# A change to a kernel

A Trainium2 kernel in raw Bass. Each change is traced through the code before it is run; then its result is given, and at the end why.

## The inputs

From the reference program:

~~~python
D_MODEL = 1024
BATCH = 1
SEQ = 512
DEPTH = 2
EPS = 1e-6
GRID_W = 64
D_MIX = D_MODEL
HEAD_DIM = 64
ATT_HEADS = (D_MIX // 2) // HEAD_DIM
ATT_KV_HEADS = 2
ATT_GROUP = ATT_HEADS // ATT_KV_HEADS
ATT_WIDTH = ATT_HEADS * HEAD_DIM
KV_WIDTH = ATT_KV_HEADS * HEAD_DIM
ATT_SCALE = HEAD_DIM ** -0.5
Q_BLOCK = 128
ROPE_THETA = 10000.0
ROPE_AXIS_DIM = HEAD_DIM // 2
HGRN_WIDTH = D_MIX // 4
HGRN_DK = 64
HGRN_DV = 64
HGRN_HEADS = HGRN_WIDTH // HGRN_DV
HGRN_CHUNK = 16
CONV_WIDTH = D_MIX - ATT_WIDTH - HGRN_WIDTH
CONV_KERNEL = 31
CONV_PAD = (CONV_KERNEL - 1) // 2
D_FF = 4 * D_MODEL
IN_COLS = ATT_WIDTH + 2 * KV_WIDTH + 5 * HGRN_WIDTH + 2 * CONV_WIDTH
ROT_DIM = HEAD_DIM // 4
ROPE_THETA_2 = 500000.0
NORM_EPS = 1e-6
NEG_INF = -1e30
NSA_HEADS = 8
NSA_GROUPS = 2
NSA_HPG = NSA_HEADS // NSA_GROUPS
CMP_LEN = 32
CMP_STRIDE = 16
CMP_HIDDEN = 256
SLC_LEN = 64
SLC_TOPN = 8
WINDOW = 256
SB_HEADS = 8
GLA_HEADS = 4
GLA_DK = 64
GLA_DV = 128
GLA_RANK = 16
GLA_TAU = 16.0
def setup_inputs(seed=0):
    out = dict(first_inputs(seed))
    for name, value in second_inputs(seed + 1).items():
        if name != "x":
            out[name + "_2"] = value
    return out
def setup_inputs(seed=0):
    import zlib
    import numpy as np
    out = dict(_drawn_inputs(seed))
    spreads = {}
    factors = {'q_norm': 8.0,
     'k_norm': 8.0,
     'conv_b': 3.014,
     'conv_ln_b': 5.975,
     'norm_mix_2': 4.705,
     'b_gate_2': 8.0,
     'nsa_cmp_pos_k_2': 8.0,
     'nsa_cmp_pos_v_2': 17.612,
     'nsa_cmp_wk1_2': 3.882,
     'nsa_cmp_wk2_2': 3.671,
     'gla_b_alpha_2': 4.363,
     'gla_norm_2': 8.0,
     'fox_b_f_2': 46.613,
     'norm_ff_2': 3.64,
     'norm_final_2': 7.995}
    for name, (base, spread) in spreads.items():
        noise = np.random.default_rng([zlib.crc32(name.encode()), seed]).standard_normal(out[name].shape)
        drawn = base * np.exp(spread * noise) if base else spread * noise
        out[name] = jnp.asarray(drawn.astype(out[name].dtype))
    for name, factor in factors.items():
        out[name] = (out[name] * factor).astype(out[name].dtype)
    return out
~~~

## The kernel

This version passes the check below. Parts that the changes do not touch are left out, as marked.

~~~python
from contextlib import ExitStack
import numpy as np
import concourse.bass as bass
from concourse import mybir
F32 = mybir.dt.float32
F32R = mybir.dt.float32r
BF16 = mybir.dt.bfloat16
I32 = mybir.dt.int32
U8 = mybir.dt.uint8
ALU = mybir.AluOpType
ACT = mybir.ActivationFunctionType
AX_X = mybir.AxisListType.X
P = 128
T = 512
NT = T // P
D = 1024
NK = D // P
DEPTH = 2
HD = 64
EPS = 1e-6
UNIT = 1024
WB = 3
FF = 4 * D
# ... lines 24 to 27 left out
FB = FF // D
# ... lines 29 to 46 left out
for _name, _n in (("norm_mix", 8), ("norm_ff", 8), ("b_gate", 32), ("pe_k", 16), ("pe_v", 16), ("b_alpha", 2),
                  ("gla_norm", 1), ("fox_b", 1), ("final", 8)):
# ... lines 49 to 55 stand in the diff
GROUPS2 = [("nsa_in", [(8, 1)] * 11), ("stick_in", [(8, 1)] * 12), ("mix0", MIX),
           ("gla_in", [(8, 1)] * 12), ("mix1", MIX), ("fox_in", [(8, 1)] * 12), ("mix2", MIX),
# ... lines 58 to 74 stand in the diff
    x_in, consts_in, masks_in, rope_in, cmpmask_in, freq_in = (
        given[n] for n in ("x", "consts", "masks", "rope", "cmpmask", "freq"))
    vec1_in, vec2_in, w1_in, w2_in, pos_in, cmpw_in, cmpw2_in, alpha_in = (
        given[n] for n in ("vec1", "vec2", "stream1", "stream2", "positions", "cmpw", "cmpw2", "alpha"))
    ctx = ExitStack()
    with ctx:
        used = {}
        def sb(name, shape, dt=F32, scope=ctx):
            used[name] = used.get(name, 0) + 1
            name = f"{name}_{used[name]}"
            tile = scope.enter_context(nc.sbuf_tensor(name, shape, dt))
            rest = (-(int(np.prod(shape[1:])) * BYTES[dt]) // 32 * 32) % ALIGN
            if rest:
                scope.enter_context(nc.sbuf_tensor(f"{name}_pad", [P, rest], U8))
            return tile
        sems = []
        def sem(name):
            s = ctx.enter_context(nc.semaphore(name))
# ... lines 93 to 100 stand in the diff
        w_lo = sb("w_lo", [P, WB, UNIT], F32R)
        C = sb("C", [P, len(CONSTS), P])
        ident, ones, pair_ones, rot1, rot2, neg_tri, neg_ones = (C[:, i, :] for i in range(7))
# ... lines 104 to 113 left out
        pair = sb("pair", [P, 2, T])
        yt = sb("yt", [P, 2, T])
# ... lines 116 to 119 left out
        B = [banks[:, i, :] for i in range(6)]
        dve_chain, act_chain = sem("dve_chain"), sem("act_chain")
        consts_loaded, masks_loaded, rope_loaded, pos_loaded = (sem("consts_loaded"), sem("masks_loaded"),
                                                                sem("rope_loaded"), sem("pos_loaded"))
        x_loaded = [sem(f"x_loaded{i}") for i in range(2)]
# ... lines 125 to 130 stand in the diff
        out_split, conv_split = sem("out_split"), sem("conv_split")
        x_scaled, h_split, mid_ready = sem("x_scaled"), sem("h_split"), sem("mid_ready")
        attention_sems = [[sem(f"{n}_{i}") for n in ("s_ready", "max_ready", "exp_done", "p_normed", "pt_turned", "pt_ready",
                                                     "pv_done", "o_free")] for i in range(2)]
        v_turned, v_ready, p_scaled = sem("v_turned"), sem("v_ready"), sem("p_scaled")
        softplus_ready, rate_ready, key_ready, decay_summed = (sem("softplus_ready"), sem("rate_ready"), sem("key_ready"),
                                                               sem("decay_summed"))
        gap_ready, decay_ready, terms_ready, level_scored, level_kept = (
            sem("gap_ready"), sem("decay_ready"), sem("terms_ready"), sem("level_scored"), sem("level_kept"))
# ... lines 140 to 156 left out
        def up(s, n=1):
            total[s.num] = total.get(s.num, 0) + n
            return s
        def since(s):
            return begin.get(s.num, 0)
        def new_layer():
            begin.update(total)
        pe, act, dve, pool, sp = nc.tensor, nc.scalar, nc.vector, nc.gpsimd, nc.sync
# ... lines 165 to 167 left out
        def split_hi(u):
# ... lines 169 to 180 stand in the diff
        def wait_lo(eng, u):
            mine = by_dve(u)
            eng.wait_ge(lo_split_dve if mine else lo_split, sum(by_dve(x) == mine for x in range(u + 1)))
        def split_lo_dve(u):
# ... lines 185 to 216 stand in the diff
                self.operands = operands or (lambda nk: (hH, hL))
                self.tiles = [(u, t, x[5] + t) for u, x in enumerate(UNITS) if (x[0], x[2]) == (layer, group)
                              for t in range(x[4])]
                self.first = self.tiles[0][2]
                self.k = 0
            def some(self, tile, ks, ready, opens, closes):
                u, t, n = self.tiles[tile]
                _, _, _, nk, ntile, _ = UNITS[u]
# ... lines 225 to 229 left out
                for j, k in enumerate(ks):
                    ready(k)
                    c = k * ntile * P + t * P
                    wh, wl = w_hi[:, u % WB, c:c + P], w_lo[:, u % WB, c:c + P]
# ... lines 234 to 238 left out
            def products(self, count=None, ready=None, sums=None):
                for _ in range(len(self.tiles) if count is None else min(count, len(self.tiles))):
                    self.part(NK, ready, sums)
                    ready = sums = None
            def part(self, count, ready=None, sums=None):
                if self.tiles:
                    u, t, n = self.tiles[0]
                    _, _, _, nk, ntile, _ = UNITS[u]
                    H, Lo = self.operands(nk)
                    if self.k == 0:
                        wait_lo(pe, u)
                        if n >= 2:
                            pe.wait_ge(acc_free[n % 2], n // 2)
                    for k in range(self.k, min(nk, self.k + count)):
                        if ready:
                            ready(k)
                        c = k * ntile * P + t * P
                        wh, wl = w_hi[:, u % WB, c:c + P], w_lo[:, u % WB, c:c + P]
                        pe.matmul(acc[n % 2][:, :], wh, H[:, k, :], start=(k == 0), stop=False)
                        pe.matmul(acc[n % 2][:, :], wl, H[:, k, :], start=False, stop=False)
                        last = pe.matmul(acc[n % 2][:, :], wh, Lo[:, k, :], start=False, stop=(k == nk - 1))
                        if sums:
                            sums(k)
                    self.k = k + 1
                    if self.k == nk:
                        last.then_inc(acc_ready[n % 2], 1)
                        self.tiles.pop(0)
                        self.k = 0
            def evacuate(self, take, count=None):
                for _ in range(len(self.tiles) if count is None else min(count, len(self.tiles))):
                    u, _, n = self.tiles.pop(0)
                    dve.wait_ge(acc_ready[n % 2], n // 2 + 1)
                    take(n - self.first, acc[n % 2], acc_free[n % 2], n // 2 + 1)
                    if u + 2 < len(UNITS) and by_dve(u + 2):
                        split_lo_dve(u + 2)
            def split_ahead(self, count=None):
                for _ in range(len(self.tiles) if count is None else min(count, len(self.tiles))):
                    u, t, _ = self.tiles.pop(0)
                    if t == UNITS[u][4] - 1:
                        split_hi(u + WB)
# ... lines 279 to 309 left out
        def sum_squares(r, sq):
            if r:
                pe.wait_ge(rstd_ready, r)
            pe.wait_ge(sq_added, (NK - 1) * (r + 1))
            pe.matmul(B[0][:, :], ones, sq[:, 0, :], start=True, stop=True).then_inc(sq_summed, 1)
        def out_pe(layer, early, late, ready, out_tiles=None):
# ... lines 316 to 322 left out
        def out_act(layer, gains, y, sq):
            ahead = Group(layer, "out")
            first = ahead.first
# ... lines 326 to 332 left out
        def add_and_scale(r, tiles, y, hi, lo, sq, scaled=True):
            for k in range(NK + 1):
                if k < NK:
                    tiles.evacuate(add_to_x, 1)
                if k:
                    if scaled:
                        scale_dve(r, y, hi, lo, k - 1)
                    if scaled or k < NK:
                        add_square(r, sq, k - 1)
        def out_dve(layer, y, hi, lo, sq):
            add_and_scale(2 * layer + 1, Group(layer, "out"), y, hi, lo, sq)
        def h_ready(r):
            return lambda k: pe.wait_ge(h_split, NK * r + k + 1)
# ... lines 346 to 375 stand in the diff
            def added(k):
                n = first + k
                ahead.split_ahead(1)
                act.wait_ge(acc_free[n % 2], n // 2 + 1)
            if last:
# ... lines 381 to 388 stand in the diff
                dve.wait_ge(free, value)
# ... lines 390 to 404 stand in the diff
                (self.s_ready, self.max_ready, self.exp_done, self.p_normed, self.pt_turned, self.pt_ready, self.pv_done,
# ... lines 406 to 611 left out
        def turn_pe(tiles, base, turn_banks=TURN_BANKS):
# ... lines 613 to 625 left out
        class Recurrence:
# ... lines 627 to 673 left out
            def dve(self, run, q, ks, both, other=None, take=None, side=None):
                dve.tensor_scalar(self.refs[:, run, 0:self.dirs, 0:NT - 1], self.BB[run][:, :, P:T:P], -1.0, None, ALU.mult)\
                    .then_inc(up(refs_ready), 1)
                for s in range(self.n + 2):
# ... lines 678 to 687 left out
                    if 1 <= s <= self.n:
                        d, h = self.steps[s - 1]
                        if h:
# ... lines 691 to 693 left out
                            KK, QQ = (self.QK[:, (s - 1) % 2, i, :] for i in range(2))
# ... lines 695 to 759 left out
            def pe(self, run, q, both, other=None, side=None):
                for s in range(self.n):
# ... lines 762 to 774 left out
                    QQ, KK = (self.QK[:, s % 2, 1, :], self.QK[:, s % 2, 0, :]) if h else (q, both)
# ... lines 776 to 872 left out
        def angles_dve(k):
            turn = 2 * np.pi
            parts = [6.28125]
# ... lines 876 to 908 left out
        def next_gains(layer):
            if layer == LAYERS - 1:
                return None
            at = V1["norm_mix"] if layer + 1 < DEPTH else V2["norm_mix"]
            return vecs[(layer + 1) % 2][:, at:at + NK]
        def first_layer(layer):
            vec = vecs[layer % 2]
            new_layer()
            scope = ExitStack()
            with scope:
# ... lines 919 to 929 stand in the diff
                terms = sb("terms", [P, 6, T], F32, scope)
                phases = {}
                with ExitStack() as s1:
                    phases["att"] = dict(P=sb("probs", [P, 3, 2, T], F32, s1), PT=sb("probsT", [P, 2, NT, T], F32, s1),
# ... lines 934 to 947 left out
                att = PairAttention(attention_sems[0], passes, A["P"], A["PT"], A["stat"], None, 0, take_output=split_pair,
                                    p_scaled=p_scaled)
# ... lines 950 to 955 left out
                def on_tensor():
# ... lines 957 to 1030 left out
                            last.then_inc(up(conv_var), 1)
# ... lines 1032 to 1038 stand in the diff
                        r, d = i // 2, i % 2
                        f, t = Z[:, forget_at[d] + r, :], 3 * (i % 2)
                        n = FIRST_TILE[layer, "first_in"] + 4 + i
# ... lines 1042 to 1116 left out
                    att.act(side=conv_act)
                    for j in range(2):
                        act.wait_ge(conv_pre, since(conv_pre) + j + 1)
                        act.activation(conv_s[:, j, :], conv_c[:, j, :], ACT.Sigmoid).then_inc(up(conv_gate), 1)
# ... lines 1121 to 1127 stand in the diff
                                                SCALE, None, ALU.mult))
                    dve.wait_ge(rstd_ready, 2 * layer + 1)
                    def to_Z(first):
                        def take(i, a, free, value):
                            dve.tensor_tensor(Z[:, first + i, :], a[:, :], rstd[:, :], ALU.mult).then_inc(up(free), 1)
# ... lines 1133 to 1211 left out
                    def conv_dve(slot):
# ... lines 1213 to 1231 left out
                        if slot == CONV_NORM + 4:
                            dve.wait_ge(conv_rstd, since(conv_rstd) + 1)
                            for j in range(2):
                                g, b = V1["ln_g"] + j, V1["ln_b"] + j
                                link(dve, dve.tensor_tensor(conv_c[:, j, :], conv_c[:, j, :], tmp[:, :], ALU.mult))
                                dve.tensor_scalar(conv_c[:, j, :], conv_c[:, j, :], vec[:, g:g + 1], vec[:, b:b + 1],
                                                  ALU.mult, ALU.add).then_inc(up(conv_pre), 1)
                    att.dve(side=conv_dve)
                    for j in range(2):
                        dve.wait_ge(conv_gate, since(conv_gate) + 3 + j)
                        link(dve, dve.tensor_tensor(conv_c[:, j, :], conv_c[:, j, :], conv_s[:, j, :], ALU.mult))
                        link(dve, dve.tensor_copy(hH[:, 6 + j, :], conv_c[:, j, :]))
                        dve.tensor_tensor(hL[:, 6 + j, :], conv_c[:, j, :], hH[:, 6 + j, :], ALU.subtract)\
# ... lines 1245 to 1251 stand in the diff
                on_scalar()
                on_vector()
        stacked, cmp_loaded, blocks_ready, hidden_ready, hidden_gelu, cmp_made, cmp_taken, cmp_turned = (
            sem(n) for n in ("stacked", "cmp_loaded", "blocks_ready", "hidden_ready", "hidden_gelu", "cmp_made",
                             "cmp_taken", "cmp_turned"))
        mask_loaded = sem("mask_loaded")
        cmp_scored, cmp_shifted, cmp_exped, cmp_normed, cmp_flat, cmp_kept = (
            sem(n) for n in ("cmp_scored", "cmp_shifted", "cmp_exped", "cmp_normed", "cmp_flat", "cmp_kept"))
# ... lines 1260 to 1264 left out
        out_scaled, out_turned, out_copied, out_squared, out_rstd, out_normed, out_normed_act = (
            sem(n) for n in ("out_scaled", "out_turned", "out_copied", "out_squared", "out_rstd", "out_normed",
                             "out_normed_act"))
        gate_opened_nsa, y_split = sem("gate_opened_nsa"), sem("y_split")
        def second_layer(layer):
            vec = vecs[layer % 2]
            new_layer()
            scope = ExitStack()
            with scope:
# ... lines 1274 to 1279 stand in the diff
                small = sb("small", [P, T], F32, scope)
# ... lines 1281 to 1286 stand in the diff
                    sig = sb("sig", [P, 4, T], F32, s1)
                with ExitStack() as s1:
                    stack = sb("stack", [P, 4, T], F32, s1)
                    blocks_sb = sb("cblocks", [P, 16, 62], F32, s1)
# ... lines 1291 to 1304 left out
                with ExitStack() as s1:
                    part = sb("sp_part_sb", [P, 2, 1280], F32, s1)
# ... lines 1307 to 1321 left out
                for t in range(4):
                    nsa.append([
                        dict(kind="causal", q=Z0[:, t, :], k=Z0[:, 6, :], gate=3 * t + 1,
                             v=lambda kt, a: turned0[7][:, kt, HD * a:HD * a + HD],
                             first=(cv[:, t % 2, :], probs_c[:, t // 2, :])),
# ... lines 1327 to 1421 left out
                def on_tensor():
# ... lines 1423 to 1579 left out
                    gated.products()
                    pe.wait_ge(v_ready, since(v_ready) + 14)
                    fox.pe(Group(layer, "gate3"))
# ... lines 1583 to 1589 stand in the diff
                def on_scalar():
                    rstd_act(2 * layer)
                    for kv in range(2):
                        act.dma_start(cw1[kv].rearrange("p j c -> p (j c)"),
                                      cmpw_in[layer - DEPTH, kv]).then_inc(up(cmp_loaded, 16), 16)
                        act.dma_start(cw2[kv].rearrange("p m c -> p (m c)"),
                                      cmpw2_in[layer - DEPTH, kv]).then_inc(up(cmp_loaded, 16), 16)
                    nsa_in = Group(layer, "nsa_in")
                    first = nsa_in.first
# ... lines 1599 to 1612 left out
                    def mix(branch, amid, behind):
                        ahead = Group(layer, f"mix{branch}")
# ... lines 1615 to 1715 left out
                    first = gate3.first
                    fox.act(gate3)
                    ahead = Group(layer, "mix3")
                    for n in range(NK):
                        col = V2["b_gate"] + 3 * NK + n
                        act.wait_ge(acc_free[(first + n) % 2], (first + n) // 2 + 1)
                        act.activation(Z0[:, n, :], Z0[:, n, :], ACT.Sigmoid, bias=vec[:, col:col + 1])\
                            .then_inc(up(gate_opened), 1)
# ... lines 1724 to 1730 stand in the diff
                    def take_to(tile, scaled=0):
                        def take(i, a, free, value):
                            if i < scaled:
                                ins = dve.scalar_tensor_tensor(tile(i), a[:, :], SCALE, rstd[:, :], ALU.mult, ALU.mult)
                            else:
                                ins = dve.tensor_tensor(tile(i), a[:, :], rstd[:, :], ALU.mult)
                            ins.then_inc(up(free), 1)
# ... lines 1738 to 1771 left out
                    for g in range(2):
                        for blk in range(2):
                            at = 256 * blk
# ... lines 1775 to 1808 left out
                        def take(t, a, free, value):
                            i, half = t % 4, t // 8
                            n, f = NK * branch + 4 * half + i, 4 * half + i
                            if t % 8 < 4:
                                if half:
                                    dve.wait_ge(branch_mixed, since(branch_mixed) + NK * branch + 4)
                                dve.tensor_tensor(sig[:, i, :], a[:, :], rstd[:, :], ALU.mult).then_inc(up(free), 1)
                                dve.wait_ge(free, value)
                                dve.drain().then_inc(up(gate_scaled), 1)
                                return
                            dve.wait_ge(gate_opened, since(gate_opened) + n + 1)
                            add_branch(branch, f, sig[:, i, :], a, free, value)
# ... lines 1821 to 1912 left out
                    for i in range(4):
# ... lines 1914 to 1919 left out
                        dve.tensor_tensor(yL[:, i, :], heads[i], yH[:, i, :], ALU.subtract).then_inc(up(y_split), 1)
                    mix(2)
                    fox.dve(Group(layer, "gate3"), take_to(to_Z0))
                    def take_last(i, a, free, value):
                        dve.wait_ge(gate_opened, since(gate_opened) + 3 * NK + i + 1)
                        add_branch(3, i, Z0[:, i, :], a, free, value)
                        dve.wait_ge(branch_mixed, since(branch_mixed) + 3 * NK + i + 1)
                        link(dve, dve.tensor_copy(hH[:, i, :], mixed[:, i, :]))
# ... lines 1928 to 1934 stand in the diff
# ... lines 1935 to 1939 left out
        for layer in range(DEPTH):
            first_layer(layer)
        for layer in range(DEPTH, LAYERS):
# ... lines 1943 to 1951 left out
    for name, half, width, n in (("rot1", 16, 32, HD), ("rot2", 8, 16, 16)):
# ... lines 1953 to 1984 left out
    return a.reshape(a.shape[0], -1, P).transpose(0, 2, 1)
# ... lines 1986 to 1992 stand in the diff
    return w.reshape(w.shape[0], w.shape[1], 2, 4, HD).transpose(0, 1, 3, 2, 4).reshape(w.shape)
def head_rows(w):
    return np.concatenate([head_order(w[:, 0:512].swapaxes(1, 2)).swapaxes(1, 2), w[:, 512:]], axis=1)
def stream1(w_in, w_out, up, down):
# ... lines 1997 to 2002 left out
def stream2(w_in, w_branch, w_out, up, down):
# ... lines 2004 to 2013 left out
    units = cut(np.concatenate([q, rest, small], axis=2)) + cut(sb_w) + mix(0)
    units += cut(np.concatenate([gla, gla_g], axis=2)) + mix(1) + cut(fox) + mix(2) + gate(3) + branch(3) + cut(w_out)
    return np.stack(units + mlp_units(up, down), axis=1)
def kernel(x, w_in, w_out, norm_mix, norm_mlp, q_norm, k_norm, hgrn_lb_fwd, hgrn_lb_bwd, hgrn_norm, conv_w, conv_b,
# ... lines 2018 to 2031 left out
    final = np.broadcast_to(a(norm_final_2)[None], (DEPTH, D))
# ... lines 2033 to 2053 left out
~~~

## The check

Each version is built for the chip and then run in the instruction-level simulator with its race detector on. The run must end, and the outputs must be finite and agree with the reference within bounds. A version can fail by a data race, a semaphore race, a deadlock, NaN or inf, wrong values, a read of memory that it has not written, or a refusal by the build. The simulator fills memory that was never written with NaN and refuses most reads of bytes that still belong to an earlier tile.

## Change 1, to the kernel above

~~~diff
--- before.py
+++ after.py
@@ -49,7 +49,22 @@
     V2[_name] = _at
     _at += _n
 NV2 = _at
-FF_GROUPS = [g for b in range(FB) for g in ((f"up{b}", [(8, 1)] * 8), (f"down{b}", [(8, 1)] * 8))]
+QUADS = 4
+HALVES = 2
+PRODUCTS = ("A11", "A12", "S1", "S4", "S2", "S3", "A22")
+LOW_ORDER = ("A11", "A12", "S1", "S2", "S4", "S3", "A22")
+X_SLOT = dict(A11=0, A12=1, S1=2, S4=3, S2=0, S3=1, A22=2)
+W_QUAD = dict(A11=0, A12=1, S1=0, S4=3, S2=0, S3=2, A22=1)
+W_SUM = dict(S1=0, S2=2, S3=4, A22=6)
+PRODUCT_BANK = dict(A11=0, A12=2, S1=4, S4=4, S2=0, S3=0, A22=0)
+OPENS = ("A11", "A12", "S1")
+PRODUCT_TO = dict(A11=(0, 0), A12=(0, 0), S1=(1, 1), S4=(0, 1), S2=(0, 1), S3=(1, 1), A22=(1, 0))
+TAKEN = ("A11", "S1", "A12", "S4", "S2", "S3", "A22")
+MULS = HALVES * len(PRODUCTS)
+def taken_after(name):
+    return HALVES * (TAKEN.index(name) + 1)
+FF_GROUPS = [g for b in range(FB - 1) for g in ((f"up{b}", [(8, 1)] * 8), (f"mul{b}", [(2, 0)] * MULS))]
+FF_GROUPS += [(f"up{FB - 1}", [(8, 1)] * 8), (f"down{FB - 1}", [(8, 1)] * 8)]
 GROUPS1 = [("first_in", [(8, 1)] * 12), ("late_in", [(8, 1)] * 8), ("out", [(8, 1)] * 8)] + FF_GROUPS
 ROTATED = (0, 1, 2, 3, 6, 8)
 MIX = ([(8, 1)] * 4 + [(4, 2)] * 2) * 2
@@ -58,17 +73,33 @@
            ("gate3", [(8, 1)] * 8), ("mix3", [(4, 2)] * 4), ("out", [(8, 1)] * 8)] + FF_GROUPS
 LAYERS = 2 * DEPTH
 def plan_units():
-    units, first_tile, n = [], {}, 0
+    units, first_tile, first_mul, quads_at, n = [], {}, {}, {}, 0
     for layer in range(LAYERS):
         j = 0
         for group, shapes in GROUPS1 if layer < DEPTH else GROUPS2:
             first_tile[layer, group] = n
+            if group.startswith("mul"):
+                b = int(group[3:])
+                first_mul[layer, b], quads_at[layer, b] = len(units), j
+                units += [(layer, -1, group, nk, ntile, n) for nk, ntile in shapes]
+                j += QUADS * HALVES
+                continue
             for nk, ntile in shapes:
                 units.append((layer, j, group, nk, ntile, n))
                 n += ntile
                 j += 1
-    return units, first_tile
-UNITS, FIRST_TILE = plan_units()
+    return units, first_tile, first_mul, quads_at
+UNITS, FIRST_TILE, FIRST_MUL, QUADS_AT = plan_units()
+def mul_of(u):
+    layer, _, group, _, _, _ = UNITS[u]
+    if not group.startswith("mul"):
+        return None
+    b = int(group[3:])
+    return layer * (FB - 1) + b, u - FIRST_MUL[layer, b]
+RANK = []
+for _u in range(len(UNITS)):
+    RANK.append((RANK[-1] if RANK else -1) + (mul_of(_u) is None))
+BY_RANK = [u for u in range(len(UNITS)) if mul_of(u) is None]
 def ranges(kind, qt):
     return {"full": (0, NT), "causal": (0, qt + 1), "window": (max(0, qt - 2), qt + 1), "fox": (0, qt + 1)}[kind]
 def program(nc, given, out):
@@ -93,8 +124,10 @@
             sems.append(s)
             return s
         xT = sb("xT", [P, NK, T])
-        hH = sb("hH", [P, NK, T], F32R)
-        hL = sb("hL", [P, NK, T], F32R)
+        with ExitStack() as s0:
+            hH = sb("hH", [P, NK, T], F32R, s0)
+            hL = sb("hL", [P, NK, T], F32R, s0)
+        quads = sb("quads", [P, QUADS, HALVES, UNIT])
         rstd = sb("rstd", [P, T])
         w_raw = sb("w_raw", [P, 2, UNIT])
         w_hi = sb("w_hi", [P, WB, UNIT], F32R)
@@ -125,6 +158,11 @@
         vec_loaded, stored, matrices_loaded = sem("vec_loaded"), sem("stored"), sem("matrices_loaded")
         w_loaded = [sem(f"w_loaded{i}") for i in range(2)]
         hi_split, lo_split, lo_split_dve = sem("hi_split"), sem("lo_split"), sem("lo_split_dve")
+        quad_loaded = [sem(f"quad_loaded{i}") for i in range(QUADS)]
+        w_summed, mul_used = sem("w_summed"), sem("mul_used")
+        mid_made, x_summed, x_high, x_low = sem("mid_made"), sem("x_summed"), sem("x_high"), sem("x_low")
+        product_ready, product_taken = sem("product_ready"), sem("product_taken")
+        rows_turned, rows_taken = sem("rows_turned"), sem("rows_taken")
         acc_ready = [sem(f"acc_ready{i}") for i in range(2)]
         acc_free = [sem(f"acc_free{i}") for i in range(2)]
         sq_ready, sq_added, sq_summed, rstd_ready = sem("sq_ready"), sem("sq_added"), sem("sq_summed"), sem("rstd_ready")
@@ -169,12 +207,28 @@
             if u >= len(UNITS):
                 return
             _, _, _, nk, ntile, _ = UNITS[u]
-            w = nk * ntile * P
-            act.wait_ge(w_loaded[u % 2], 16 * (u // 2 + 1))
+            if mul_of(u) is None:
+                w, at = nk * ntile * P, RANK[u]
+                act.wait_ge(w_loaded[at % 2], 16 * (at // 2 + 1))
+                raw = w_raw[:, at % 2, 0:w]
+            else:
+                w, (g, m) = UNIT, mul_of(u)
+                name, half = PRODUCTS[m // HALVES], m % HALVES
+                if name in W_SUM:
+                    act.wait_ge(w_summed, 4 * HALVES * g + W_SUM[name] + half + 1)
+                else:
+                    act.wait_ge(quad_loaded[W_QUAD[name]], 16 * HALVES * (g + 1))
+                raw = quads[:, W_QUAD[name], half, :]
             if u >= WB:
-                n = UNITS[u - WB][5] + UNITS[u - WB][4] - 1
-                act.wait_ge(acc_ready[n % 2], n // 2 + 1)
-            act.activation(w_hi[:, u % WB, 0:w], w_raw[:, u % 2, 0:w], ACT.Copy).then_inc(hi_split, 1)
+                before = mul_of(u - WB)
+                if before is None:
+                    n = UNITS[u - WB][5] + UNITS[u - WB][4] - 1
+                    act.wait_ge(acc_ready[n % 2], n // 2 + 1)
+                elif before[1] % HALVES == 0:
+                    act.wait_ge(mul_used, len(PRODUCTS) * before[0] + before[1] // HALVES + 1)
+                else:
+                    act.wait_ge(product_ready, MULS * before[0] + before[1] + 1)
+            act.activation(w_hi[:, u % WB, 0:w], raw, ACT.Copy).then_inc(hi_split, 1)
         def by_dve(u):
             layer, j, group, _, _, _ = UNITS[u]
             return layer < DEPTH and j >= 2 and group in ("first_in", "late_in")
@@ -185,32 +239,51 @@
             _, _, _, nk, ntile, _ = UNITS[u]
             w = nk * ntile * P
             dve.wait_ge(hi_split, u + 1)
-            dve.tensor_tensor(w_lo[:, u % WB, 0:w], w_raw[:, u % 2, 0:w], w_hi[:, u % WB, 0:w], ALU.subtract)\
+            dve.tensor_tensor(w_lo[:, u % WB, 0:w], w_raw[:, RANK[u] % 2, 0:w], w_hi[:, u % WB, 0:w], ALU.subtract)\
                 .then_inc(lo_split_dve, 1)
         def load_unit(u):
             layer, j, _, nk, ntile, _ = UNITS[u]
-            w = nk * ntile * P
-            if u >= 2:
-                wait_lo(sp, u - 2)
-            sp.dma_start(w_raw[:, u % 2, 0:w], (w1_in if layer < DEPTH else w2_in)[layer % DEPTH, j, :, 0:w])\
-                .then_inc(w_loaded[u % 2], 16)
+            w, at = nk * ntile * P, RANK[u]
+            if at >= 2:
+                wait_lo(sp, BY_RANK[at - 2])
+            sp.dma_start(w_raw[:, at % 2, 0:w], (w1_in if layer < DEPTH else w2_in)[layer % DEPTH, j, :, 0:w])\
+                .then_inc(w_loaded[at % 2], 16)
+        def load_quad(layer, b, i):
+            if i == 0:
+                if b:
+                    wait_lo(sp, FIRST_MUL[layer, b - 1] + MULS - 1)
+                else:
+                    n = FIRST_TILE[layer, "out"] + NK - 1
+                    sp.wait_ge(acc_ready[n % 2], n // 2 + 1)
+            sp.dma_start(quads[:, i // HALVES, i % HALVES, :],
+                         (w1_in if layer < DEPTH else w2_in)[layer % DEPTH, QUADS_AT[layer, b] + i, :, :])\
+                .then_inc(quad_loaded[i // HALVES], 16)
         def load_vec(layer):
             n = NV1 if layer < DEPTH else NV2
             sp.dma_start(vecs[layer % 2][:, 0:n], (vec1_in if layer < DEPTH else vec2_in)[layer % DEPTH])\
                 .then_inc(vec_loaded, 16)
         def load_weights(layer):
             for u, unit in enumerate(UNITS):
-                if unit[0] == layer and u >= 2:
+                if unit[0] == layer and u >= 2 and mul_of(u) is None:
                     load_unit(u)
+                    for b in range(FB - 1):
+                        if unit[2] == f"up{b}":
+                            at = unit[5] - FIRST_TILE[layer, f"up{b}"]
+                            for i in {3: (0,), 4: (1,), 5: (2,), 6: (3,), 7: (4, 5, 6, 7)}.get(at, ()):
+                                load_quad(layer, b, i)
                 if unit[0:2] == (layer, 12) and layer + 1 < LAYERS:
                     load_vec(layer + 1)
         def split_lo(layer):
             for u, (of, _, _, nk, ntile, _) in enumerate(UNITS):
                 if of != layer or by_dve(u):
                     continue
-                w = nk * ntile * P
+                if mul_of(u) is None:
+                    w, raw = nk * ntile * P, w_raw[:, RANK[u] % 2, 0:nk * ntile * P]
+                else:
+                    m = mul_of(u)[1]
+                    w, raw = UNIT, quads[:, W_QUAD[PRODUCTS[m // HALVES]], m % HALVES, :]
                 pool.wait_ge(hi_split, u + 1)
-                pool.tensor_tensor(w_lo[:, u % WB, 0:w], w_raw[:, u % 2, 0:w], w_hi[:, u % WB, 0:w], ALU.subtract)\
+                pool.tensor_tensor(w_lo[:, u % WB, 0:w], raw, w_hi[:, u % WB, 0:w], ALU.subtract)\
                     .then_inc(lo_split, 1)
         class Group:
             def __init__(self, layer, group, operands=None):
@@ -346,30 +419,97 @@
         def split_dve(hi, lo, src):
             link(dve, dve.tensor_copy(hi, src))
             link(dve, dve.tensor_tensor(lo, src, hi, ALU.subtract))
-        def mlp_pe(layer, H2, L2, midH, midL, sq, behind=None):
+        def product_bank(name, t):
+            return B[PRODUCT_BANK[name] + t]
+        def products_pe(g, layer, b, XH, XL):
+            for i, name in enumerate(PRODUCTS):
+                pe.wait_ge(x_low, len(PRODUCTS) * g + LOW_ORDER.index(name) + 1)
+                for half in range(HALVES):
+                    u = FIRST_MUL[layer, b] + HALVES * i + half
+                    wait_lo(pe, u)
+                    for t in range(2):
+                        if half == 0 and name not in OPENS:
+                            before = [x for x in PRODUCTS[:i] if PRODUCT_BANK[x] == PRODUCT_BANK[name]][-1]
+                            pe.wait_ge(product_taken, MULS * g + taken_after(before) - 1 + t)
+                        elif half == 0 and g:
+                            before = [x for x in PRODUCTS if PRODUCT_BANK[x] == PRODUCT_BANK[name]][-1]
+                            pe.wait_ge(product_taken, MULS * (g - 1) + taken_after(before) - 1 + t)
+                        for kk in range(2):
+                            k, c = 2 * half + kk, slice(t * P, t * P + P)
+                            xh, xl = XH[:, X_SLOT[name], k, c], XL[:, X_SLOT[name], k, c]
+                            wh, wl = w_hi[:, u % WB, kk * T:kk * T + T], w_lo[:, u % WB, kk * T:kk * T + T]
+                            bank, ends = product_bank(name, t)[:, :], half == HALVES - 1 and kk == 1
+                            pe.matmul(bank, xh, wh, start=(name in OPENS and k == 0), stop=False, skip_group_check=True)
+                            pe.matmul(bank, xl, wh, start=False, stop=False, skip_group_check=True)
+                            last = pe.matmul(bank, xh, wl, start=False, stop=ends, skip_group_check=True)
+                        if half == HALVES - 1:
+                            last.then_inc(product_ready, 1)
+                        elif t == 1:
+                            last.then_inc(mul_used, 1)
+        def rows_back_pe(layer, k, rows):
+            if k == 0:
+                pe.wait_ge(product_taken, MULS * (layer + 1) * (FB - 1))
+            if k >= 2:
+                pe.wait_ge(rows_taken, NK * layer + k - 1)
+            for t in range(NT):
+                last = pe.transpose(B[1 + k % 2][:, t * P:(t + 1) * P], rows[:, t, k * P:(k + 1) * P], ident)
+            last.then_inc(rows_turned, 1)
+        def mlp_pe(layer, H2, L2, midH, midL, XH, XL, rows, sq, behind=None):
             r = 2 * layer + 1
             for b in range(FB):
-                Group(layer, f"up{b}", lambda nk: (H2, L2)).products(
-                    ready=h_ready(r) if b == 0 else None,
-                    sums=(lambda k: sum_squares(r, sq) if k == NK - 1 else None) if b == 0 else None)
+                ups = Group(layer, f"up{b}", lambda nk: (H2, L2))
+                if b < FB - 1:
+                    ups.products(ready=h_ready(r) if b == 0 else None,
+                                 sums=(lambda k: sum_squares(r, sq) if k == NK - 1 else None) if b == 0 else None)
+                    products_pe(layer * (FB - 1) + b, layer, b, XH, XL)
+                    continue
+                for k in range(NK):
+                    ups.products(1)
+                    rows_back_pe(layer, k, rows)
                 down = Group(layer, f"down{b}", lambda nk: (midH, midL))
-                ready = lambda k, b=b: pe.wait_ge(mid_ready, since(mid_ready) + NK * b + k + 1)
-                if b < FB - 1 or behind is None:
+                ready = lambda k: pe.wait_ge(mid_ready, since(mid_ready) + k + 1)
+                if behind is None:
                     down.products(ready=ready)
                     continue
                 for k in range(NK):
                     down.products(1, None if k else ready)
                     behind(k)
-        def mlp_act(layer, gains, y, sq, side=None, last=None):
-            for b in range(FB):
-                Group(layer, f"up{b}").split_ahead()
-                ahead = Group(layer, f"down{b}")
-                if b == FB - 1:
-                    break
+        def parts_of(mid, spare):
+            first, second = slice(0, T // 2), slice(T // 2, T)
+            return dict(A11=mid[:, 0:4, first], A12=mid[:, 4:8, first], A21=mid[:, 0:4, second], A22=mid[:, 4:8, second],
+                        S1=mid[:, 0:4, second], S2=mid[:, 0:4, first], S4=mid[:, 4:8, first],
+                        S3=spare[:, :, :].rearrange("p a (h t) -> p (a h) t", h=2))
+        def high_act(g, name, parts, XH):
+            slot = X_SLOT[name]
+            if name in ("A11", "A12", "A22"):
+                act.wait_ge(mid_made, NK * g + (4 if name == "A11" else NK))
+            else:
+                act.wait_ge(x_summed, 4 * g + ("S3", "S1", "S2", "S4").index(name) + 1)
+            before = [x for x in PRODUCTS[:PRODUCTS.index(name)] if X_SLOT[x] == slot]
+            if before:
+                act.wait_ge(product_ready, MULS * g + HALVES * (PRODUCTS.index(before[-1]) + 1))
+            elif g:
+                before = [x for x in PRODUCTS if X_SLOT[x] == slot]
+                act.wait_ge(product_ready, MULS * (g - 1) + HALVES * (PRODUCTS.index(before[-1]) + 1))
+            act.activation(XH[:, slot, :, :], parts[name], ACT.Copy).then_inc(x_high, 1)
+        HIGH_AT = {0: "A12", 1: "S1", 2: "S2", 3: "S4", 5: "S3", 7: "A22"}
+        def mlp_act(layer, gains, y, sq, XH, mid, spare, side=None, last=None):
+            parts = parts_of(mid, spare)
+            for b in range(FB - 1):
+                g = layer * (FB - 1) + b
+                ups = Group(layer, f"up{b}")
                 for k in range(NK):
-                    ahead.split_ahead(1)
+                    ups.split_ahead(1)
+                    if k == 4:
+                        high_act(g, "A11", parts, XH)
                     if side and b == 1:
                         side(k)
+                for m in range(MULS):
+                    if m in HIGH_AT:
+                        high_act(g, HIGH_AT[m], parts, XH)
+                    split_hi(FIRST_MUL[layer, b] + m + WB)
+            Group(layer, f"up{FB - 1}").split_ahead()
+            ahead = Group(layer, f"down{FB - 1}")
             first = ahead.first
             if gains is not None:
                 act.wait_ge(vec_loaded, 16 * (layer + 2))
@@ -381,8 +521,83 @@
                 last(added)
             else:
                 scale_act(2 * layer + 2, gains, y, sq, added)
-        def mlp_dve(layer, midH, midL, r_sb, y, sq, side=None):
+        def mlp_dve(layer, midH, midL, XH, XL, mid, rows, r_sb, y, sq, side=None):
+            parts = parts_of(mid, r_sb)
+            dve.memset(rows[:, :, :], 0.0)
             dve.wait_ge(rstd_ready, 2 * layer + 2)
+            def part(i, a, free, value):
+                z = mid[:, i, :]
+                dve.scalar_tensor_tensor(z, a[:, :], 0.0, rstd[:, :], ALU.max, ALU.mult).then_inc(up(free), 1)
+                dve.wait_ge(free, value)
+                dve.tensor_tensor(z, z, z, ALU.mult).then_inc(mid_made, 1)
+            def x_sum(g, name, first, second, op):
+                n = 4 * g + ("S3", "S1", "S2", "S4").index(name)
+                dve.wait_ge(mid_made, NK * g + (4 if name == "S3" else NK))
+                if n:
+                    dve.wait_ge(x_summed, n)
+                dve.tensor_tensor(parts[name], parts[first], parts[second], op).then_inc(x_summed, 1)
+            def low(g, name):
+                n = len(PRODUCTS) * g + LOW_ORDER.index(name)
+                dve.wait_ge(x_high, n + 1)
+                dve.tensor_tensor(XL[:, X_SLOT[name], :, :], parts[name], XH[:, X_SLOT[name], :, :], ALU.subtract)\
+                    .then_inc(x_low, 1)
+            def w_sum(g, b, name, half):
+                n = 4 * HALVES * g + W_SUM[name] + half
+                first, second, into, unread = dict(S1=(2, 0, 0, "A11"), S3=(3, 2, 2, None), S2=(3, 0, 0, "S1"),
+                                                   A22=(1, 0, 1, "A12"))[name]
+                if unread:
+                    wait_lo(dve, FIRST_MUL[layer, b] + HALVES * PRODUCTS.index(unread) + half)
+                for q in (first, second):
+                    dve.wait_ge(quad_loaded[q], 16 * HALVES * (g + 1))
+                if n:
+                    dve.wait_ge(w_summed, n)
+                dve.tensor_tensor(quads[:, into, half, :], quads[:, first, half, :], quads[:, second, half, :], ALU.subtract)\
+                    .then_inc(w_summed, 1)
+            def take(g, name):
+                half, n = PRODUCT_TO[name]
+                for t in range(2):
+                    at = MULS * g + taken_after(name) - 2 + t
+                    dve.wait_ge(product_ready, MULS * g + HALVES * PRODUCTS.index(name) + t + 1)
+                    if at:
+                        dve.wait_ge(product_taken, at)
+                    into = rows[:, 2 * half + t, n * T:n * T + T]
+                    dve.tensor_tensor(into, product_bank(name, t)[:, :], into, ALU.add).then_inc(product_taken, 1)
+            for b in range(FB - 1):
+                g = layer * (FB - 1) + b
+                ups = Group(layer, f"up{b}")
+                for k in range(NK):
+                    if k == NK - 1:
+                        w_sum(g, b, "S1", 0)
+                    ups.evacuate(part, 1)
+                    if k == 3:
+                        x_sum(g, "S3", "A11", "A21", ALU.subtract)
+                    if k == 5:
+                        low(g, "A11")
+                    if side and b == 1:
+                        side(k)
+                x_sum(g, "S1", "A21", "A22", ALU.add)
+                low(g, "A12")
+                w_sum(g, b, "S1", 1)
+                x_sum(g, "S2", "S1", "A11", ALU.subtract)
+                low(g, "S1")
+                x_sum(g, "S4", "A12", "S2", ALU.subtract)
+                take(g, "A11")
+                low(g, "S2")
+                low(g, "S4")
+                w_sum(g, b, "S2", 0)
+                w_sum(g, b, "S2", 1)
+                take(g, "S1")
+                take(g, "A12")
+                low(g, "S3")
+                w_sum(g, b, "S3", 0)
+                w_sum(g, b, "S3", 1)
+                low(g, "A22")
+                take(g, "S4")
+                w_sum(g, b, "A22", 0)
+                w_sum(g, b, "A22", 1)
+                take(g, "S2")
+                take(g, "S3")
+                take(g, "A22")
             def hidden(i, a, free, value):
                 r = r_sb[:, i % 2, :]
                 dve.scalar_tensor_tensor(r, a[:, :], 0.0, rstd[:, :], ALU.max, ALU.mult).then_inc(up(free), 1)
@@ -390,15 +605,13 @@
                 link(dve, dve.tensor_tensor(r, r, r, ALU.mult))
                 link(dve, dve.tensor_copy(midH[:, i, :], r))
                 dve.tensor_tensor(midL[:, i, :], r, midH[:, i, :], ALU.subtract).then_inc(up(mid_ready), 1)
-            for b in range(FB):
-                Group(layer, f"up{b}").evacuate(hidden)
-                down = Group(layer, f"down{b}")
-                if b == FB - 1:
-                    break
-                for k in range(NK):
-                    down.evacuate(add_to_x, 1)
-                    if side and b == 1:
-                        side(k)
+            ups = Group(layer, f"up{FB - 1}")
+            for k in range(NK):
+                ups.evacuate(hidden, 1)
+                dve.wait_ge(rows_turned, NK * layer + k + 1)
+                dve.tensor_tensor(xT[:, k, :], B[1 + k % 2][:, :], xT[:, k, :], ALU.add).then_inc(rows_taken, 1)
+            down = Group(layer, f"down{FB - 1}")
+            dve.wait_ge(rows_taken, NK * (layer + 1))
             add_and_scale(2 * layer + 2, down, y, hH, hL, sq, layer < LAYERS - 1)
         class PairAttention:
             def __init__(self, sems_of, passes, P_sb, PT_sb, stat, gate, fill, extra=None, take_output=None, p_scaled=None):
@@ -919,11 +1132,16 @@
                 conv_u = sb("conv_u", [P, 2, T + 30], F32, scope)
                 conv_c = sb("conv_c", [P, 2, T], F32, scope)
                 with ExitStack() as mlp_scope:
-                    midH = sb("midH", [P, NK, T], F32R, mlp_scope)
-                    midL = sb("midL", [P, NK, T], F32R, mlp_scope)
+                    with ExitStack() as s1:
+                        midH = sb("midH", [P, NK, T], F32R, s1)
+                        midL = sb("midL", [P, NK, T], F32R, s1)
+                    XH = sb("XH", [P, 4, 4, T // 2], F32R, mlp_scope)
+                    XL = sb("XL", [P, 4, 4, T // 2], F32R, mlp_scope)
                     H2 = sb("H2", [P, NK, T], F32R, mlp_scope)
                     L2 = sb("L2", [P, NK, T], F32R, mlp_scope)
                     pair_r = sb("relu_sb", [P, 2, T], F32, mlp_scope)
+                    hidden_rows = sb("hidden", [P, NK, T], F32, mlp_scope)
+                    rows = sb("rows", [P, NT, D], F32, mlp_scope)
                 Z = sb("Z", [P, 20, T], F32, scope)
                 cum = sb("cum", [P, 2, 2, T + 1], F32, scope)
                 both_keys = sb("both_keys", [P, 2, T], F32, scope)
@@ -1032,7 +1250,7 @@
                     att.pe(side=conv_pe)
                     out_tiles.some(1, [0, 1, 2], out_ready, False, False)
                     out_pe(layer, None, [3, 6, 7], out_ready, out_tiles)
-                    mlp_pe(layer, H2, L2, midH, midL, pair)
+                    mlp_pe(layer, H2, L2, midH, midL, XH, XL, rows, pair)
                 def on_scalar():
                     rstd_act(2 * layer)
                     def rates_act(i):
@@ -1121,7 +1339,7 @@
                     act.preload_act_table_set(LOG_EXP)
                     next_bounds_act()
                     out_act(layer, vec[:, V1["norm_mlp"]:V1["norm_mlp"] + NK], yt, pair)
-                    mlp_act(layer, next_gains(layer), yt, pair, None if layer else angles_act)
+                    mlp_act(layer, next_gains(layer), yt, pair, XH, hidden_rows, pair_r, None if layer else angles_act)
                 def on_vector():
                     dve.wait_ge(vec_loaded, 16 * (layer + 1))
                     link(dve, dve.tensor_scalar(vec[:, V1["q_norm"]:V1["q_norm"] + 1], vec[:, V1["q_norm"]:V1["q_norm"] + 1],
@@ -1245,7 +1463,7 @@
                             .then_inc(up(conv_split), 1)
                     next_bounds_dve(vec)
                     out_dve(layer, yt, H2, L2, pair)
-                    mlp_dve(layer, midH, midL, pair_r, yt, pair, None if layer else angles_dve)
+                    mlp_dve(layer, midH, midL, XH, XL, hidden_rows, rows, pair_r, yt, pair, None if layer else angles_dve)
                 on_sync()
                 on_gpsimd()
                 on_tensor()
@@ -1274,6 +1492,9 @@
                 with ExitStack() as s1:
                     midH = sb("midH2", [P, NK, T], F32R, s1)
                     midL = sb("midL2", [P, NK, T], F32R, s1)
+                with ExitStack() as s1:
+                    XH = sb("XH2", [P, 4, 4, T // 2], F32R, s1)
+                    XL = sb("XL2", [P, 4, 4, T // 2], F32R, s1)
                 mixed = sb("mixed", [P, NK, T], F32, scope)
                 yH = sb("yH", [P, 4, T], F32R, scope)
                 yL = sb("yL", [P, 4, T], F32R, scope)
@@ -1281,6 +1502,8 @@
                 with ExitStack() as s1:
                     H2, L2 = sb("H2_2", [P, NK, T], F32R, s1), sb("L2_2", [P, NK, T], F32R, s1)
                     pair_r = sb("relu2", [P, 2, T], F32, s1)
+                    hidden_rows = sb("hidden2", [P, NK, T], F32, s1)
+                    rows = sb("rows2", [P, NT, D], F32, s1)
                 Z0 = sb("Z0", [P, 12, T], F32, scope)
                 Z1 = sb("Z1", [P, 12, T], F32, scope)
                 with ExitStack() as s1:
@@ -1583,7 +1806,7 @@
                     Group(layer, "mix3", operands).products(
                         ready=lambda k: pe.wait_ge(fox.o_free, since(fox.o_free) + k + 1))
                     out_pe(layer, [0, 1, 2, 3], [4, 5, 6, 7], lambda k: pe.wait_ge(out_split, since(out_split) + k + 1))
-                    mlp_pe(layer, H2, L2, midH, midL, pair,
+                    mlp_pe(layer, H2, L2, midH, midL, XH, XL, rows, pair,
                            (lambda k: turn_out_pe(k - 1) if 0 < k < NK - 1 else None) if final else None)
                     if final:
                         end_pe()
@@ -1724,7 +1947,7 @@
                     for n in range(NK):
                         ahead.split_ahead(1)
                     out_act(layer, vec[:, V2["norm_ff"]:V2["norm_ff"] + NK], yt, pair)
-                    mlp_act(layer, next_gains(layer), yt, pair, last=last_act if final else None)
+                    mlp_act(layer, next_gains(layer), yt, pair, XH, hidden_rows, pair_r, last=last_act if final else None)
                 def on_vector():
                     dve.wait_ge(vec_loaded, 16 * (layer + 1))
                     dve.wait_ge(rstd_ready, 2 * layer + 1)
@@ -1928,7 +2151,7 @@
                         dve.tensor_tensor(hL[:, i, :], mixed[:, i, :], hH[:, i, :], ALU.subtract).then_inc(up(out_split), 1)
                     Group(layer, "mix3").evacuate(take_last)
                     out_dve(layer, yt, H2, L2, pair)
-                    mlp_dve(layer, midH, midL, pair_r, yt, pair)
+                    mlp_dve(layer, midH, midL, XH, XL, hidden_rows, rows, pair_r, yt, pair)
                     if final:
                         end_dve()
                 on_sync()
@@ -1986,7 +2209,15 @@
 def tiles(w, nk, cols):
     return w.reshape(w.shape[0], nk, P, cols).transpose(0, 2, 1, 3).reshape(w.shape[0], P, nk * cols)
 def mlp_units(up, down):
-    return [u for b in range(FB) for u in cut(up[:, :, b * D:(b + 1) * D]) + cut(down[:, b * D:(b + 1) * D])]
+    units = []
+    for b in range(FB):
+        rows = down[:, b * D:(b + 1) * D]
+        units += cut(up[:, :, b * D:(b + 1) * D]) + (quarters(rows) if b < FB - 1 else cut(rows))
+    return units
+def quarters(w):
+    half = D // 2
+    return [tiles(w[:, k * half + i * half // 2:k * half + (i + 1) * half // 2, n * half:n * half + half], 2, half)
+            for k, n in ((0, 0), (1, 0), (0, 1), (1, 1)) for i in range(HALVES)]
 def cut(w):
     return [tiles(w[:, :, j:j + P], NK, P) for j in range(0, w.shape[2], P)]
 def head_order(w):
~~~

### Trace

1. The hunks in order.
   - Constants and `FF_GROUPS`: the first three `down` groups become `mul{b}` groups of 14 units with `ntile` 0.
   - `plan_units`, `mul_of`, `RANK`, `BY_RANK`: unit numbering.
   - `hH`/`hL` move into a closed scope, and `quads` (32 KiB) lies over them.
   - Fourteen semaphores are added.
   - `split_hi`, `load_unit`, `load_quad`, `load_weights`, `split_lo`: two weight sources.
   - `products_pe`, `rows_back_pe`, `mlp_pe`: banks B[0..5], then B[1] and B[2].
   - `parts_of`, `high_act`, `mlp_act`, `mlp_dve`: operands XH/XL, `mid`, spare and `rows`.
   - Layer scopes: XH/XL over midH/midL; `hidden` and `rows` (16 KiB each) appended.
   - `mlp_units`/`quarters`: host layout.

2. Algebra. `quarters` yields (k,n) = (0,0),(1,0),(0,1),(1,1), so quads 0..3 are B11, B21, B12, B22.
   - `w_sum`: S1 puts B12-B11 (T1) in quad 0; S2 puts B22-T1 (T2) in quad 0; S3 puts B22-B12 in quad 2; A22 puts B21-T2 in quad 1.
   - Operands: S1=A21+A22, S2=S1-A11, S3=A11-A21, S4=A12-S2.
   - Bank 0 holds P1, then P1+P6, then +P7, then + A22(B21-T2). Bank 4 holds P5, then P5+P3.
   - Takes: (0,0) gets P1+P2. (0,1) gets (P5+P3)+(P1+P6). (1,1) gets P5+(P1+P6+P7). (1,0) gets the last bank-0 sum.
   These are the four quadrants of the Winograd form, with correct signs.

3. Does accumulation survive? `start=(name in OPENS and k == 0)` opens only A11, A12 and S1, each in its own pair of banks. S4, S2, S3 and A22 add with start off. The Trainium skill says a matmul without the first flag adds where the bit is set, and that vector reads do not change it. No other group opens in those banks meanwhile, since the up tiles use `acc`.

4. Host shapes: each quarter half is 256 rows by 512 columns, tiled to [128, 1024]. `kk*T` picks the k tile and `XH[:, slot, 2*half+kk, c]` matches it. Eight quarter units replace eight `cut` units, so `QUADS_AT` and later `j` agree.

5. Product banks. PE for S4 waits `product_taken >= 14g + taken_after("S1") - 1 + t` = 14g+3+t; S1 is second in `TAKEN`, so its takes are counts 3 and 4. S2 waits 1+t, S3 waits 9+t, A22 waits 11+t. For g=1, A11 waits 13+t (after A22), A12 waits 5+t, S1 waits 7+t (after S4). Every bank reuse is covered. For g=0, B[0] last held `sum_squares`; `x_low` depends on `mid_made`, which depends on `rstd_ready`.

6. Operand slots. `high_act` S2 waits product_ready 14g+2 (A11), S3 waits 14g+4, A22 waits 14g+6; next group's A11 waits 14(g-1)+10. The ACT order A11, A12, S1, S2, S4, S3, A22 equals `LOW_ORDER`, and DVE issues `low` in that order. PE's S4 wait is 7g+5.

7. In-place parts. Does S2 overwrite A11 while ACT still reads it? `low(g, "A11")` at k=5 waited for `x_high` 7g+1, so the ACT read is over. S4 over A12 follows `low(g, "A12")`. S1 over A21 follows S3 through `dve.wait_ge(x_summed, n)`. The next group's `part` comes after all seven `low` calls, A22 included.

8. Quads. S1's sum into quad 0 waits `wait_lo` on A11 of that half; lo follows hi, so both readers are done. S2's waits on S1, A22's on A12. S3 replaces quad 2, read earlier only by DVE's S1 sum. The `w_summed` order is S1 0,1; S2 2,3; S3 4,5; A22 6,7, as issued. A new group's loads wait for the lo split of mul 13, which needed `w_summed` 8g+8.
   Two DMAs share one `quad_loaded`; the skill warns against partial counts, but every wait is for 32(g+1), which both must complete.

9. Do quads over hH race? For b=0, `load_quad` waits acc_ready of the last out tile, whose products read hH/hL. At the end hH is rewritten after DVE took A22, which needs PE's product, which needed Pool's last lo split. This closes both sides.

10. Weight slots. mul 0..2 are split at up k=5,6,7; m=0..10 splits mul 3..13 and m=11..13 the next up 0..2. Mul 3 waits mul_used 7g+1, mul 4 waits product_ready 14g+2, mul 5 waits mul_used 7g+2. `mul_used` sits on the last `wl` product of t=1, so w_lo is covered too. For the next up's first three: product_ready 12, mul_used 7, product_ready 14 within the group.
    `RANK` skips muls, and `w_loaded` counts by rank.

11. Deadlock, middle group. DVE at k=7 waits for lo of mul 0 and quad 2. ACT split mul 0 at k=5 after `high_act` A11, which needs only four `mid_made`. SP issues quads 4..7 after up tile 7, which needs lo of tile 5.
    Later: DVE's `take(A11)` needs mul 1 and x_low 1; `low(S4)` needs ACT m=3, after split mul 5, which needs A12's first half, and its x_low 2 is already given. ACT's mul 8 needs w_summed 3, which DVE issues before `take(S1)`. `low(A22)` needs ACT m=7, after mul 9's mul_used 4: S4 first half, which needs S1 taken, done earlier. Mul 12 needs w_summed 7, before `take(S2)`. No cycle.
    SP for b=1 blocks at up tile 3 until mul 13 of b=0, and the running products need nothing further from SP.

12. `rows`. `dve.memset(rows...)` increments nothing, and the first take at g=0 has `at` 0. Is that read stale? The skill warns that DVE queue order alone is not enough. Between them DVE waits on `mid_made` from later instructions of its own strict-FIFO queue, and on `product_ready`, which depends on later DVE work. The order thus follows only if completion of a later DVE instruction covers the earlier memset. Later takes into the same bytes wait `product_taken >= at`.
    PE's first transpose waits 42(layer+1), which is 14*3 per layer.

13. Rows back: k=2 reuses B[1] after rows_taken 8*layer+1; PE alternates an up tile and a transpose, DVE alternates `hidden` and the add. Up tile k needs acc_free of k-2, given before DVE waits for `rows_turned` k-1. `mid_ready` now counts eight per layer, and PE waits since+k+1. DVE waits `rows_taken` before adding `down` to xT.
    midH over XH is written after A22's products were taken.

14. Legality: each take has one PSUM input; ACT and DVE write XH/XL as F32R, as `w_hi` and `w_lo` are; Pool reads only SBUF. The first-layer MLP scope grows from 68 to 100 KiB and the second-layer overlay from 36 to 68; the full totals depend on left-out lines. `angles_act`/`angles_dve` moved from down1 to up1 and their bodies are left out too.

15. Weighing: no count disagreed and no cycle appeared. The riskiest new access is `quads` over hH/hL, closed by `sp.wait_ge(acc_ready[n % 2], n // 2 + 1)`. Residual risks are the memset's indirect order, the unseen space total, and rounding of the sums against the bounds. The forecast is a pass.

Verdict before the run: it passes the check (chance of passing: 77 in 100).

### Result

The version passed the check. It also gave the right result on a Trainium2 chip.

## Why change 1 passed

A near version deadlocked:

~~~text
DeadlockException: Deadlock detected!
simulate(): machine quiescent with 53 timeline(s) still parked — deadlock:
  core 0 I-2241: parked on SemWait { wait: SyncWait { sync_type: semaphore, id: 127, ant_name: Some("product_taken"), wait_mode: sem_ge_imm, wait_value: Some(3), wait_reg: None }, receive_overhead_ns: 29 }
  core 0 I-2260: parked on De
~~~

From that version to this one:

~~~diff
--- before.py
+++ after.py
@@ -56,5 +56,5 @@
 X_SLOT = dict(A11=0, A12=1, S1=2, S4=3, S2=0, S3=1, A22=2)
 W_QUAD = dict(A11=0, A12=1, S1=0, S4=3, S2=0, S3=2, A22=1)
-W_SUM = dict(S1=0, S3=2, S2=4, A22=6)
+W_SUM = dict(S1=0, S2=2, S3=4, A22=6)
 PRODUCT_BANK = dict(A11=0, A12=2, S1=4, S4=4, S2=0, S3=0, A22=0)
 OPENS = ("A11", "A12", "S1")
~~~

The place most easily broken is the numbering of the in-place weight sums. `w_sum` forms `n = 4 * HALVES * g + W_SUM[name] + half` and does `dve.wait_ge(w_summed, n)` before its own increment. `w_summed` has no other incrementer, so the offsets must follow DVE's issue order: S1, S2, S3, A22.

`W_SUM = dict(S1=0, S2=2, S3=4, A22=6)` does that: the waits are 0 to 7, each met by the preceding sums. ACT agrees: S2's first split needs `w_summed` 3, which S2's first sum gives.

The near version had S3=2, S2=4. At g=0 the first S2 sum then waits for 4 with only S1's two increments made. The S3 sums that would supply 3 and 4 stand later on the same DVE queue, behind the blocked wait. `take(g, "S1")` also stands behind it, so `product_taken` stays at 2 after `take(g, "A11")`. PE's S4 products wait for `taken_after("S1") - 1 + t` = 4 - 1 + 0 = 3, which is the printed `wait_value: Some(3)`. The printed part of the message does not show DVE's own wait; the changed line and this count lead to it.

The deciding rule comes from the code: a wait on an engine's queue must not need an increment placed later on that queue.

The trace in hindsight. Step 8 decided it: "S1 0,1; S2 2,3; S3 4,5; A22 6,7, as issued", exactly what the near version breaks.

Step 11 has two false clauses, both harmless. For its middle group, `high_act` A11 "needs only four `mid_made`"; for g ≥ 1 it waits for 8g+4 and also `product_ready` 14(g-1)+10, as step 6 says. No cycle follows, since DVE has taken A22 by then. Nor does SP for b=1 first block "at up tile 3 until mul 13": its load of up tile 2 already waits for the lo split of that group's up tile 0, which Pool makes after mul 13's. That split needs nothing further from SP, so again no cycle follows.

The pass settles step 12's memset order and step 15's space and rounding doubts for these inputs. The Trainium skill also reports that one intervening DVE op removed the stale read.

Step 14 leaves the space totals and moved side functions to left-out lines; step 3's claim that the up tiles use `acc` outside the product banks also needs one.

To carry over. When one engine chains its own steps through a counting semaphore with offsets from a table, check that the offsets rise in the order in which that engine issues the steps, and that the other engines' waits use the same table.
